# A change to a kernel

A Trainium2 kernel in raw Bass. Each change is traced through the code before it is run; then its result is given, and at the end why.

## The inputs

From the reference program:

~~~python
D_MODEL = 2048
BATCH = 1
SEQ = 512
DEPTH = 1
DEC_BATCH = 8
DEC_SEQ = 1
PAST_LEN = 512
PAGE_SIZE = 128
ATTN_HEADS = 8
ATTN_HEAD_DIM = 128
IDX_HEADS = 16
IDX_HEAD_DIM = 64
TOPK_MAX = 256
Q_BLOCK = 128
RET_HEADS = 8
RET_DK = 128
RET_DV = 128
RET_CHUNK = 128
ROPE_BASE = 10000.0
D_FF = 4 * D_MODEL
EPS = 1e-6
MIX_WIDTH = ATTN_HEADS * ATTN_HEAD_DIM + RET_HEADS * RET_DV
PROJ_SPLITS = (ATTN_HEADS * ATTN_HEAD_DIM, ATTN_HEAD_DIM, ATTN_HEAD_DIM,
               IDX_HEADS * IDX_HEAD_DIM, IDX_HEAD_DIM, IDX_HEADS,
               RET_HEADS * RET_DK, RET_HEADS * RET_DK, RET_HEADS * RET_DV, RET_HEADS * RET_DV)
PROJ_WIDTH = sum(PROJ_SPLITS)
kernel_name = 'dsa_retention_parallel_hybrid_step'
_drawn_inputs = setup_inputs
def setup_inputs(seed: int = 0) -> dict:
    key = jax.random.key(seed)
    ks = jax.random.split(key, 17)
    n_pages = PAST_LEN // PAGE_SIZE
    used = DEC_BATCH * n_pages
    n_pool = used + max(1, used // 4)
    f32 = jnp.float32
    gamma = 1.0 - jnp.exp2(-5.0 - jnp.arange(RET_HEADS, dtype=f32))
    ret_std = jnp.sqrt(1.0 / (1.0 - gamma ** 2)) * (RET_DK ** -0.5)
    page_table = jax.random.permutation(ks[6], n_pool)[:used].reshape(DEC_BATCH, n_pages).astype(jnp.int32)
    return {
        'x_prompt': jax.random.normal(ks[0], (BATCH, SEQ, D_MODEL), f32),
        'x_sample': jax.random.normal(ks[1], (DEC_BATCH, DEC_SEQ, D_MODEL), f32),
        'cache_k': jax.random.normal(ks[2], (n_pool, PAGE_SIZE, ATTN_HEAD_DIM), f32),
        'cache_v': jax.random.normal(ks[3], (n_pool, PAGE_SIZE, ATTN_HEAD_DIM), f32),
        'cache_idx_k': jax.random.normal(ks[4], (n_pool, PAGE_SIZE, IDX_HEAD_DIM), f32),
        'state_ret': jax.random.normal(ks[5], (DEC_BATCH, RET_HEADS, RET_DK, RET_DV), f32) * ret_std[None, :, None, None],
        'page_table': page_table,
        'norm1_g': 1.0 + 0.02 * jax.random.normal(ks[7], (D_MODEL,), f32),
        'w_in': jax.random.normal(ks[8], (D_MODEL, PROJ_WIDTH), f32) * (D_MODEL ** -0.5),
        'idx_k_norm_g': 1.0 + 0.02 * jax.random.normal(ks[9], (IDX_HEAD_DIM,), f32),
        'idx_k_norm_b': 0.02 * jax.random.normal(ks[10], (IDX_HEAD_DIM,), f32),
        'w_out': jax.random.normal(ks[11], (MIX_WIDTH, D_MODEL), f32) * (MIX_WIDTH ** -0.5),
        'norm2_g': 1.0 + 0.02 * jax.random.normal(ks[12], (D_MODEL,), f32),
        'w_up': jax.random.normal(ks[13], (D_MODEL, D_FF), f32) * (D_MODEL ** -0.5),
        'w_down': jax.random.normal(ks[14], (D_FF, D_MODEL), f32) * (D_FF ** -0.5),
        'final_norm_g': 1.0 + 0.02 * jax.random.normal(ks[15], (D_MODEL,), f32),
    }
def setup_inputs(seed=0):
    import zlib
    import numpy as np
    out = dict(_drawn_inputs(seed))
    spreads = {}
    factors = {'norm2_g': 3.364, 'final_norm_g': 2.733}
    for name, (base, spread) in spreads.items():
        noise = np.random.default_rng([zlib.crc32(name.encode()), seed]).standard_normal(out[name].shape)
        drawn = base * np.exp(spread * noise) if base else spread * noise
        out[name] = __import__('jax').numpy.asarray(drawn.astype(out[name].dtype))
    for name, factor in factors.items():
        out[name] = (out[name] * factor).astype(out[name].dtype)
    return out
~~~

## The kernel

This version passes the check below. Parts that the changes do not touch are left out, as marked.

~~~python
from contextlib import ExitStack, contextmanager
import concourse.bass as bass
from concourse import mybir
P = 128
D = 2048
KT = D // P
NP_, NS = 512, 8
T = NP_ + NS
HT = T // 2
QB = NP_ // P
NH = 8
IH, ID = 16, 64
# ... lines 13 to 48 left out
class Chain:
# ... lines 50 to 62 left out
    def loop(self, count, per):
        at, n = self.at, self.n
        with self.eng.Fori(0, count) as i:
            self.at, self.n = at + i * per, n
            yield i
            assert self.n - n == per, f"{self.n - n} steps in a round, not {per}"
        self.at, self.n = at, n + count * per
def build(nc, x_prompt, x_sample, cache_k, cache_v, cache_idx_k, state_ret, page_table, norm1_g, w_in,
# ... lines 71 to 73 left out
    with ctx:
# ... lines 75 to 79 left out
        a_hi = at("a_hi", 0, [P, KT, T], F32R)
        a_lo = at("a_lo", 33280, [P, KT, T], F32R)
# ... lines 82 to 85 left out
        mix = at("mix", M0, [P, KT, T])
# ... lines 87 to 92 left out
        qa = at("qa", R0 + 16640, [P, NH, T])
# ... lines 94 to 104 left out
        rq = at("rq", R0, [P, T])
        rk = at("rk", R0 + 2080, [P, T])
        rv = at("rv", R0 + 4160, [P, T])
# ... lines 108 to 115 left out
        for name, shape, dt, nbytes in (
                ("rb", [P, T], F32, 2080), ("ones", [P, P], F32, 512), ("gcol", [P, 48], F32, 192),
                ("st", [P, 88], F32, 352), ("const", [P, 376], F32, 1504), ("kt", [P, T], F32, 2080),
# ... lines 119 to 124 left out
        rb, ones, gcol, st, const, kt, vtok, vs, kit, wi, am, pt_i = small.values()
# ... lines 126 to 193 left out
        zeta, gamma = const[:, 256:288].rearrange("p (k h) -> p k h", h=NH), const[:, 288:296]
# ... lines 195 to 214 left out
        def done(n):
# ... lines 216 to 284 left out
        (s_t1h, s_t1p, s_t1, s_xb, s_n2, s_n2m, s_n2v, s_n2s, s_nf, s_nfm, s_nfv, s_nfs, s_yt,
         s_yx, s_ye, s_out, s_rn, s_chain) = (
# ... lines 287 to 306 left out
        def _(sp):
# ... lines 308 to 352 left out
            with sp.Fori(0, NH) as i:
# ... lines 354 to 394 left out
            sp.wait_ge(s_rst, 16 * NH + 16)
            sp.wait_ge(s_rso, 16 * NH + 16)
            sp.wait_ge(s_head, NH + 1)
# ... lines 398 to 407 left out
            def load_hidden(c, s):
                if c == 0:
# ... lines 410 to 412 left out
                    else:
                        sp.wait_ge(s_used, done(SLOTS * (UP_GROUPS - 1) + (0, 0, 0, 1, 1, 2, 3)[s]))
                elif c == 1:
                    sp.wait_ge(s_used, done(SLOTS * UP_GROUPS - 1))
                    if s in (4, 5):
                        sp.wait_ge(s_hid, 32 * UP_GROUPS)
                    elif s == 6:
                        sp.wait_ge(s_hcl, UP_GROUPS)
                else:
                    last = UP_GROUPS + DOWN_GROUPS * (c - 1) - 1
                    sp.wait_ge(s_used, done(SLOTS * last + s))
# ... lines 424 to 431 left out
            for g in range(GROUPS):
# ... lines 433 to 437 left out
                elif UP_GROUPS < g < GROUPS - 1:
# ... lines 439 to 461 left out
                    c, gg = divmod(g - UP_GROUPS, DOWN_GROUPS)
                    if c + 1 < CHUNKS:
                        for s in (((0, 1), (2, 3), (4, 5), (6,)) if c else ((), (0, 1, 2), (3, 4), (5, 6)))[gg]:
                            load_hidden(c + 1, s)
            for n, (s, count, tb, half) in enumerate(PIECES):
                sp.wait_ge(s_fin[s], count)
                cols = slice(half * D // 2, (half + 1) * D // 2)
                sp.dma_start(y_p[0, tb * P:(tb + 1) * P, cols], out_t[:, tb, cols]).then_inc(s_out, 16)
            sp.wait_ge(s_fin[1], ACT_PIECES + 1)
            sp.dma_start(y_s.rearrange("b o d -> (b o) d"), out_s[:, :]).then_inc(s_out, 16)
            sp.wait_ge(s_out, 16 * (2 * QB + 1))
        @block.gpsimd
        def _(pool):
            def low(n, four_i=0, cols=P):
                slot, raw = n % RING, n % 2
                pool.wait_ge(s_hi, four_i + n + 1)
                pool.wait_ge(s_raw[raw], 8 * four_i + 16 * (n // 2 + 1))
                for part in (slice(0, 4), slice(4, 8)):
                    last = nc.gpsimd.tensor_tensor(w_lo[:, slot, part, 0:cols], w_raw[:, raw, part, 0:cols],
                                                   w_hi[:, slot, part, 0:cols].bitcast(F32), ALU.subtract)
                last.then_inc(s_lo, 1)
            def low_units(first, last):
                with pool.Fori(0, (last - first) // RING) as i:
                    for u in range(RING):
                        low(first + u, 4 * i)
# ... lines 487 to 493 stand in the diff
            for n in range(unit_of(TILE_OUT) + 4, UNITS):
                low(n)
            def low_slot(g, s, which):
                b, count = blk_of(g, which)
                n = SLOTS * g + s
                pool.wait_ge(s_hi, done(n))
                pool.wait_ge(s_blk[b], count)
                if s == S_W7:
                    pool.wait_ge(s_sum, summed(g, S_W7))
                for part in (slice(0, 4), slice(4, 8)):
                    last = nc.gpsimd.tensor_tensor(w_lo[:, ring(n), part, :], raw[:, b, part, :],
                                                   w_hi[:, ring(n), part, :].bitcast(F32), ALU.subtract)
                last.then_inc(s_lo, 1)
            low_slot(0, 0, "22")
            low_slot(0, 2, "11")
            for g in range(GROUPS):
                low_slot(g, 3, "12")
                low_slot(g, 6, "21")
                if g + 1 < GROUPS:
                    low_slot(g + 1, 0, "22")
                    low_slot(g + 1, 2, "11")
        @block.tensor
        def _(pe):
            def unit(n, slot, hi, lo, out, first, last, k0=0, cols=P, ready=None):
                pe.wait_ge(s_lo, n + 1)
                for k in range(8):
                    if ready:
                        ready(k0 + k)
                    for half in range(2):
                        for part, (w, a) in enumerate(((w_hi, hi), (w_hi, lo), (w_lo, hi))):
                            last_mm = nc.tensor.matmul(
                                out[:, half, :], w[:, slot, k, 0:cols], a[:, k0 + k, half * HT:(half + 1) * HT],
                                start=(first and k == 0 and part == 0), stop=(last and k == 7 and part == 2))
                return last_mm
            def tile(m, m_static, n, base_unit, cols=P, ready=None, between=None):
                out = pair(m_static % 2)[0:cols]
                if m_static >= 2:
                    pe.wait_ge(s_evac, m - 1)
                a = unit(n, base_unit % RING, a_hi, a_lo, out, True, False, 0, cols, ready)
                a.then_inc(s_used, 1)
                if between:
                    between()
                b = unit(n + 1, (base_unit + 1) % RING, a_hi, a_lo, out, False, True, 8, cols, ready)
                b.then_inc(s_used, 1)
# ... lines 538 to 547 stand in the diff
                return nc.tensor.transpose(out, x, ident[0:n, 0:n])
            def mm(out, lhsT, rhs, start=True, stop=True):
                return nc.tensor.matmul(out, lhsT, rhs, start=start, stop=stop, skip_group_check=True)
            pe.wait_ge(s_cst, 16)
            pe.wait_ge(s_xs, 16)
            for f in range(KT):
                last = turn(G[:, 0, f * NS:(f + 1) * NS], xs_in[:, f * P:(f + 1) * P], NS)
            last.then_inc(s_xt, 1)
            pe.wait_ge(s_gr, 48)
            turn(G[:, 1, 0:48], graw[:, :], 48).then_inc(s_gt, 1)
            def turn_x(half, tb):
                pe.wait_ge(s_xh[half][tb], 16)
                for q in range(2 * half, 2 * half + 2):
                    e = 8 * half + 2 * tb + q % 2
                    if e >= 4:
                        pe.wait_ge(s_xr, e - 2)
                    for r in range(4):
                        last = turn(B[:, e % 4, r * P:(r + 1) * P], x_in[:, tb, (4 * q + r) * P:(4 * q + r + 1) * P], P)
                    last.then_inc(s_xt, 1)
            for tb in range(QB):
                turn_x(0, tb)
            turn_x(1, 0)
            turn_x(1, 1)
            def x_split_and_turns(k):
                if k in (1, 2):
# ... lines 573 to 600 left out
            qi_tile(0, between=lambda: turn_tokens(kt, P, 0, 2))
            qi_tile(1, between=turn_kiwi)
# ... lines 603 to 607 left out
            qi_tile(7, between=turn_index_keys)
# ... lines 609 to 674 left out
            tile(TILE_VA, TILE_VA, unit_of(TILE_VA), unit_of(TILE_VA), between=turn_sample_probs)
            pe.wait_ge(s_xd, TAKEN0)
            pe.wait_ge(s_pv, 16 * NS * PAGES)
            for b in range(NS):
                for g in range(PAGES):
                    mm(B[:, 0, NH * b:NH * b + NH], vpages[:, PAGES * b + g, :], pt_s[:, g, NH * b:NH * b + NH],
# ... lines 681 to 684 left out
            with pe.Fori(0, NH) as i:
                m0, n0 = TILE_HEAD + 4 * i, unit_of(TILE_HEAD) + 8 * i
                e0 = 24 * i
                def head_tile(u, between=None):
                    tile(m0 + u, TILE_HEAD + u, n0 + 2 * u, unit_of(TILE_HEAD) + 2 * u, between=between)
# ... lines 690 to 692 left out
                def values_and_scores():
# ... lines 694 to 696 left out
                    for k in range(QB):
                        last = turn(B[:, x, k * P:(k + 1) * P], rv[:, k * P:(k + 1) * P], P)
                    last.then_inc(s_xp, 1)
                    turn(B[0:NS, fill(1), 0:P], rv[:, NP_:T], P).then_inc(s_xp, 1)
# ... lines 701 to 704 left out
                def output_and_decay():
# ... lines 706 to 713 left out
                    for k in range(QB):
                        last = mm(B[:, x, k * P:(k + 1) * P], rk[:, k * P:(k + 1) * P], rq[:, k * P:(k + 1) * P])
                    last.then_inc(s_xp, 1)
                    x = fill(12)
                    for k in range(QB):
                        last = turn(B[:, x, k * P:(k + 1) * P], rk[:, k * P:(k + 1) * P], P)
                    last.then_inc(s_xp, 1)
                    turn(B[0:NS, fill(13), 0:P], rk[:, NP_:T], P).then_inc(s_xp, 1)
                head_tile(0)
                head_tile(1, between=values_and_scores)
# ... lines 724 to 731 left out
                head_tile(3, between=output_and_decay)
# ... lines 733 to 746 left out
                for b in range(NS):
                    last = mm(B[:, x, b:b + 1], rs[:, b, :], rq[:, NP_ + b:NP_ + b + 1])
                last.then_inc(s_xp, 1)
                for n, cols in enumerate((slice(0, NP_), slice(NP_, T))):
                    pe.wait_ge(s_sq, 2 * i + 1 + n)
                    mm(B[:, fill(22 + n), 0:cols.stop - cols.start], ones[:, :], rv[:, cols]).then_inc(s_xp, 1)
            for n, (t, half) in enumerate(((0, 0), (1, 0), (0, 1), (1, 1))):
# ... lines 754 to 756 left out
                unit(n, n % RING, a_hi, a_lo, pair((TILE_OUT + t) % 2), half == 0, half == 1, 8 * half,
# ... lines 758 to 761 left out
            for n, (t, half) in enumerate(((14, 0), (15, 0), (14, 1), (15, 1))):
# ... lines 763 to 765 left out
                unit(n, n % RING, a_hi, a_lo, pair((TILE_OUT + t) % 2), half == 0, half == 1, 8 * half
# ... lines 767 to 811 left out
            def up(g):
                a, x = 3, 4
                split = (pair_split, pair_split, block_split(1, 4), block_split(2, 5), block_split(3, 6), None, None)
                for s in range(SLOTS):
# ... lines 816 to 818 left out
                    elif s == 2 and g:
                        pe.wait_ge(s_td, taken_dve(g - 1, "A3"))
                    elif s == 3:
                        pe.wait_ge(s_ta, taken_act(g, "Y"))
                    elif s == 4:
                        pe.wait_ge(s_ta, taken_act(g, "A1"))
                    elif s == 6:
                        pe.wait_ge(s_ta, taken_act(g, "A2"))
                    if g == 0:
                        if s == 5:
                            pe.wait_ge(s_bld, 7)
                        elif s == 6:
# ... lines 831 to 853 left out
            def down(g):
                c, gg = divmod(g - UP_GROUPS, DOWN_GROUPS)
                for s in range(SLOTS):
# ... lines 857 to 861 left out
                    elif s == 1 and g == UP_GROUPS:
                        pe.wait_ge(s_td, taken_dve(g - 1, "A3"))
                    elif s == 2:
                        pe.wait_ge(s_td, taken_dve(g - 1, "A3"))
                    elif s == 3:
                        pe.wait_ge(s_td, taken_dve(g, "Y"))
                    elif s == 4:
                        pe.wait_ge(s_td, taken_dve(g, "A1"))
                    elif s == 6:
# ... lines 871 to 897 left out
            for n, x in enumerate((sqe[:, 1, :], sqe[:, 0, :], ssum[:, :])):
                if n == 0:
                    pe.wait_ge(s_nf, 1)
                elif n == 1:
# ... lines 902 to 911 left out
        def _(act):
# ... lines 913 to 922 left out
            def token_squares(nth, tb, half):
# ... lines 924 to 928 left out
                act_fn(B[0:n, 2:4, :].rearrange("p a b -> p (a b)") if nth > 5 else
                       G[0:n, 2:4, :].rearrange("p a b -> p (a b)"), x, ACT.Square,
                       accum_out=st[0:n, 5 * half + tb:5 * half + tb + 1]).then_inc(s_ssq, 1)
# ... lines 932 to 938 left out
            for f in range(KT):
# ... lines 940 to 944 left out
                act_fn(a_hi[:, f, :], xr[:, f, :], ACT.Identity, scale=g1[:, f:f + 1]).then_inc(s_a0h, 1)
# ... lines 946 to 949 left out
            act_fn(st[:, 10:15], st[:, 5:10], ACT.Sqrt).then_inc(s_sqrt, 1)
# ... lines 951 to 962 left out
            act_fn(st[:, 10:15], st[:, 5:10], ACT.Sqrt).then_inc(s_lns, 1)
# ... lines 964 to 991 left out
            act_fn(p_s[:, :], p_s[:, :], ACT.Exp, bias=st[0:64, 42:43], accum_out=st[0:64, 43:44]).then_inc(s_exps, 1)
# ... lines 993 to 997 left out
            def mixed(first, last):
                for k in range(first, last):
                    nc.scalar.copy(a_hi[:, k, :], mix[:, k, :]).then_inc(s_t1h, 1)
            def act_head(i, last=False):
                base, i8 = unit_of(TILE_HEAD) + 4, 8 * i
                def swap(m, p):
                    act.wait_ge(s_used, 2 * m + 2)
                    for low, high_ in ((0, 64), (64, 0)):
                        ins = nc.scalar.copy(halves(t2[low:low + 64, :]), G[high_:high_ + 64, 2 * p:2 * p + 2, 0:HT])
                    ins.then_inc(s_swap, 1)
                high(base, i8)
                high(base + 1, i8)
                for b in range(QB):
                    act.wait_ge(s_nm, 4 * i + b + 1)
                    n = slice(QOFF[b], QOFF[b] + P * (b + 1))
                    act_fn(p_h[:, n], p_h[:, n], ACT.Exp, bias=st[:, 25 + b:26 + b],
                           accum_out=st[:, 29 + b:30 + b]).then_inc(s_exp, 1)
                high(base + 2, i8)
                high(base + 3, i8)
                swap(TILE_HEAD + 1 + 4 * i, (TILE_HEAD + 1) % 2)
                high(base + 4, i8)
                high(base + 5, i8)
                act.wait_ge(s_rq, i + 1)
                swap(TILE_HEAD + 2 + 4 * i, TILE_HEAD % 2)
                high(base + 6, i8)
                high(base + 7, i8)
# ... lines 1024 to 1044 stand in the diff
            def h2_scaled(j, u):
                act.wait_ge(s_evac, TILE_OUT + 2 * j + u + 1)
                if u == 0 and j:
                    act.wait_ge(s_tl4, j)
                ins = act_fn(hx[:, u, :], xr[:, 2 * j + u, :], ACT.Identity, scale=g2[:, 2 * j + u:2 * j + u + 1])
                if u:
                    ins.then_inc(s_hx, 1)
# ... lines 1052 to 1059 stand in the diff
                if j < 7:
                    act.wait_ge(s_n2, 2 * j + 3)
                else:
                    act.wait_ge(s_sqx, 2)
                for u in range(2):
                    x = xr[:, 2 * j + u, :]
                    ins = act_fn(x, x, ACT.Identity, scale=g2[:, 2 * j + u:2 * j + u + 1])
                ins.then_inc(s_h2, 1)
            def high_slot(g, s, which=None):
                n = SLOTS * g + s
                act.wait_ge(s_used, done(n - RING))
                if which:
                    b, count = blk_of(g, which)
                    act.wait_ge(s_blk[b], count)
                    if s == S_W7:
                        act.wait_ge(s_sum, summed(g, S_W7))
                    x = raw[:, b, :, :]
                else:
                    act.wait_ge(s_sum, summed(g, s))
                    x = weight_sum(g).rearrange("p (k c) -> p k c", c=P)
                nc.scalar.copy(w_hi[:, ring(n), :, :], x).then_inc(s_hi, 1)
            for j in range(8):
                if j < 7:
                    for u in range(4):
                        high(unit_of(TILE_OUT) + 4 + 4 * j + u)
# ... lines 1085 to 1114 left out
            act.wait_ge(s_used, done(1))
# ... lines 1116 to 1165 left out
            def next_slots(g):
                start_sum(g + 1)
                high_slot(g + 1, 0, "22")
                if is_up(g):
                    act.wait_ge(s_used, done(SLOTS * g + 4))
# ... lines 1171 to 1173 left out
                if g == 0:
                    act.wait_ge(s_n2v, 1)
                    act_fn(st[:, 75:80], st[:, 70:75], ACT.Sqrt).then_inc(s_n2s, 1)
# ... lines 1177 to 1194 left out
            def window(g):
# ... lines 1196 to 1202 left out
                elif prev_up:
# ... lines 1204 to 1206 left out
                elif g:
                    high_slot(g, 4)
                if is_up(g) and g:
                    if g == 1:
                        act.wait_ge(s_rel, 1)
                    act.wait_ge(s_used, done(SLOTS * g + 1))
                    act_fn(hb[:, 2:4, :], Z[:, 4:6, 0:HT], ACT.Identity, scale=-1.0).then_inc(s_ta, 1)
                if g == 1:
                    hidden_squared(0)
                    act.wait_ge(s_used, done(SLOTS * g + 2))
                    nc.scalar.copy(hb[:, 0, :], Z[:, 3, 0:HT]).then_inc(s_ta, 1)
                if g == 0:
                    high_slot(g, 4)
                    block_high(x22_hi[:, :, :], blocks[:, 1, :, HT:T])
                    act.wait_ge(s_used, done(SLOTS * g + 2))
# ... lines 1222 to 1229 left out
                if is_up(g) and g > 1:
                    act.wait_ge(s_used, done(SLOTS * g + 2))
# ... lines 1232 to 1240 left out
                    squared(0)
                    squared(1)
            for g in range(TAIL_GROUP + 1):
                window(g)
            for g in range(TAIL_GROUP + 1, GROUPS):
                tail_window(g)
            rows_of(KT - 4)
            rows_of(KT - 3)
            act.wait_ge(s_lo, lo_pool(GROUPS - 1, S_W7))
            act.wait_ge(s_sum, summed(GROUPS - 1, S_W3))
            act.wait_ge(s_end, 1)
            act_fn(sqe[:, 0, :], xr[:, KT - 2, :], ACT.Square).then_inc(s_sqf, 1)
            rows_of(KT - 2)
            act.wait_ge(s_nfv, 1)
            act_fn(st[:, 75:80], st[:, 70:75], ACT.Sqrt).then_inc(s_nfs, 1)
            rows_of(KT - 1)
            act.wait_ge(s_rn, 1)
            act.wait_ge(s_ye, KT)
            for s, _, tb, half in PIECES:
                if s == 1:
                    x = out_t[:, tb, half * D // 2:(half + 1) * D // 2]
                    act_fn(x, x, ACT.Identity, scale=st[:, 75 + tb:76 + tb]).then_inc(s_fin[1], 1)
            act_fn(out_s[:, :], out_s[:, :], ACT.Identity, scale=st[0:NS, 79:80]).then_inc(s_fin[1], 1)
        @block.vector
# ... lines 1265 to 1272 stand in the diff
                ins = v.tensor_tensor(y, y, t, ALU.mult)
                if done:
                    ins.then_inc(done, 1)
                else:
                    step(ins)
            step(v.memset(ones[:, :], 1.0))
            v.memset(st[:, :], 1.0).then_inc(s_set, 1)
            dve.wait_ge(s_xt, 1)
            v.tensor_copy(xr[:, :, NP_:T], G[:, 0, 0:KT * NS].rearrange("p (f n) -> p f n", n=NS)).then_inc(s_xr, 1)
            dve.wait_ge(s_gt, 1)
            v.tensor_copy(gcol[:, :], G[:, 1, 0:48]).then_inc(s_gc, 1)
            def x_turned(e):
                half, tb, q = e // 8, e % 8 // 2, e // 8 * 2 + e % 2
                dve.wait_ge(s_xt, e + 2)
                v.tensor_copy(xr[:, 4 * q:4 * q + 4, tb * P:(tb + 1) * P],
                              B[:, e % 4, :].rearrange("p (f n) -> p f n", n=P)).then_inc(s_xr, 1)
            for e in range(8):
                x_turned(e)
            dve.wait_ge(s_gc, 1)
            for f in range(KT):
                for e in {1: (8, 9, 10, 11), 2: (12, 13), 3: (14, 15)}.get(f, ()):
                    x_turned(e)
                dve.wait_ge(s_a0h, f + 1)
                v.scalar_tensor_tensor(out=a_lo[:, f, :], in0=xr[:, f, :], scalar=g1[:, f:f + 1],
                                       in1=a_hi[:, f, :].bitcast(F32), op0=ALU.mult, op1=ALU.subtract).then_inc(s_a0, 1)
            dve.wait_ge(s_ssq, 10)
            step(v.tensor_tensor(st[:, 5:10], st[:, 0:5], st[:, 5:10], ALU.add))
            v.tensor_scalar(st[:, 5:10], st[:, 5:10], 1.0 / D, EPS, ALU.mult, ALU.add).then_inc(s_var, 1)
            dve.wait_ge(s_sqrt, 1)
            newton(st[:, 10:15], st[:, 5:10], st[:, 15:20])
            dve.wait_ge(s_cst, 16)
            for tb in range(5):
                last = v.tensor_scalar(rdiag[:, tb, :], ident, st[:, 10 + tb:11 + tb], None, ALU.mult)
# ... lines 1306 to 1330 left out
            ki, mu, var, y5, t5 = ki5[:, :, 0:ID], st[:, 20:25], st[:, 5:10], st[:, 10:15], st[:, 15:20]
# ... lines 1332 to 1341 left out
            step(v.tensor_tensor(xc[:, :, :], ki, spread(mu), ALU.subtract))
            step(v.tensor_tensor(sq5[:, :, :], xc[:, :, :], xc[:, :, :], ALU.mult))
            step(v.tensor_reduce(var, sq5[:, :, :], X, ALU.add))
            step(v.tensor_scalar(var, var, 1.0 / ID, EPS, ALU.mult, ALU.add))
            last = v.tensor_copy(t5, var)
            last.then_inc(s_lnv, 1)
            dve.wait_ge(s_lns, 1)
            newton(y5, var, t5)
# ... lines 1350 to 1420 left out
            with step.loop(4, 4 * 4 * 2) as i:
                def take(*blocks):
                    done = {}
                    for r in range(TOPK // 8 // 4):
                        for find in (True, False):
                            for n, scores in enumerate(blocks):
                                m8 = st[0:scores.shape[0], 48 + 8 * n:56 + 8 * n]
                                if n in done:
                                    step.wait(done[n])
                                    v.tensor_copy(st[:, 65 + n:66 + n], st[:, 64:65])
                                done[n] = step.mark(v.max(m8, scores) if find else
                                                    v.match_replace(scores, m8, scores, TAKEN))
                    step.wait(done[1])
                    v.tensor_copy(st[:, 66:67], st[:, 64:65])
# ... lines 1435 to 1439 left out
            v.tensor_copy(qam[:, :].rearrange("p (b x) -> p b x", x=72)[:, :, 0:NH],
# ... lines 1441 to 1452 left out
            v.tensor_reduce(st[0:64, 42:43], p_s[:, :], X, ALU.max, negate=True).then_inc(s_nms, 1)
            dve.wait_ge(s_exps, 1)
            step(v.reciprocal(st[0:64, 44:45], st[0:64, 43:44]))
            v.tensor_scalar(p_s[:, :], p_s[:, :], st[0:64, 44:45], None, ALU.mult).then_inc(s_ps, 1)
            dve.wait_ge(s_ps, 1)
            v.tensor_scalar(diag_s[:, :], ident[0:64, 0:64], p_s[:, CL:CL + 1], None, ALU.mult).then_inc(s_dg, 1)
            dve.wait_ge(s_apt, 1)
            v.tensor_copy(pt_s[:, :, :], B[:, 0, 0:256].rearrange("p (k n) -> p k n", n=64)).then_inc(s_xd, 1)
            dve.wait_ge(s_apt, 2)
            v.tensor_copy(pown_s[:, :], B[0:NS, 1, 0:64]).then_inc(s_xd, 1)
            scaled(halves(vt[:, :]), TILE_VA, TILE_VA % 2)
            dve.wait_ge(s_y, 5)
            v.tensor_copy(vtok[:, :, :], B[:, 2, :].rearrange("p (k d) -> p k d", d=P)).then_inc(s_yd, 1)
            dve.wait_ge(s_y, 6)
            v.tensor_copy(vs[:, :], B[0:NS, 3, 0:P]).then_inc(s_yd, 1)
            dve.wait_ge(s_so, 1)
            o_pages, o_own = (B[:, b, 0:64].rearrange("p (b h) -> p h b", h=NH) for b in range(2))
            step(v.tensor_copy(mix[:, 0:NH, NP_:T], o_pages))
            v.tensor_tensor(mix[:, 0:NH, NP_:T], o_own, mix[:, 0:NH, NP_:T], ALU.add).then_inc(s_head, 1)
            def split_thirds(out, x, parts):
                hi = out[0:NS, :]
                step(v.tensor_copy(hi, x))
                for r, part in list(zip(THIRDS, parts))[1:]:
                    dst = out[r:r + NS, :]
                    last = v.tensor_copy(dst, x) if part == "hi" else v.tensor_tensor(dst, x, hi.bitcast(F32), ALU.subtract)
# ... lines 1478 to 1484 stand in the diff
                    return e % 4
                def rotate(out, m, p, s_out, nth, c):
                    dve.wait_ge(s_used, 2 * m + 2)
                    dve.wait_ge(s_swap, 2 * i + nth)
                    v.scalar_tensor_tensor(out=halves(out), in0=pair(p), scalar=c, in1=halves(cs[:, 0, :]),
                                           op0=ALU.mult, op1=ALU.mult)
                    v.scalar_tensor_tensor(out=t2[:, :], in0=t2[:, :], scalar=c, in1=cs[:, 1, :],
                                           op0=ALU.mult, op1=ALU.mult).then_inc(s_evac, 1)
                    dve.wait_ge(s_evac, m + 1)
                    v.tensor_tensor(out, out, t2[:, :], ALU.add).then_inc(s_out, 1)
                v.tensor_copy(st[:, 37:41], zeta[:, :, one(i)].rearrange("p k o -> p (k o)"))
                step(v.tensor_copy(st[:, 41:42], gamma[:, one(i)]))
                v.tensor_copy(qc[:, :], row(qa, i)[:, 0:NP_]).then_inc(s_qc, 1)
                scaled(halves(rv[:, :]), m0, TILE_HEAD % 2)
                v.tensor_copy(vtok_r[:, :, :], B[:, full(0), :].rearrange("p (k d) -> p k d", d=P)).then_inc(s_xd, 1)
                split_thirds(vs_tok, B[0:NS, full(1), 0:P], ("hi", "lo", "hi")).then_inc(s_xd, 1)
                for b in range(QB):
                    n = slice(QOFF[b], QOFF[b] + P * (b + 1))
                    x = full(2 + b)
                    v.scalar_tensor_tensor(out=p_h[:, n], in0=B[:, x, 0:P * (b + 1)], scalar=scale,
                                           in1=cmask if b == 0 else am[:, b - 1, 0:P * (b + 1)],
                                           op0=ALU.mult, op1=ALU.add).then_inc(s_xd, 1)
                    dve.wait_ge(s_xd, e0 + TAKEN0 + b + 3)
                    v.tensor_reduce(st[:, 25 + b:26 + b], p_h[:, n], X, ALU.max, negate=True).then_inc(s_nm, 1)
                for b in range(QB):
                    n = slice(QOFF[b], QOFF[b] + P * (b + 1))
                    dve.wait_ge(s_exp, 4 * i + b + 1)
                    step(v.reciprocal(st[:, 33 + b:34 + b], st[:, 29 + b:30 + b]))
                    last = v.tensor_scalar(p_h[:, n], p_h[:, n], st[:, 33 + b:34 + b], None, ALU.mult)
                last.then_inc(s_pn, 1)
                rotate(rq[:, :], m0 + 1, (TILE_HEAD + 1) % 2, s_rq, 1, 1.0)
# ... lines 1516 to 1518 left out
                rotate(rk[:, :], m0 + 2, TILE_HEAD % 2, s_rk, 2, P ** -0.5)
                v.tensor_copy(row(mix, i)[:, 0:NP_], B[:, full(10), :]).then_inc(s_xd, 1)
                dve.wait_ge(s_dh, 32 * i + 32)
                v.tensor_tensor(sd_h[:, :].rearrange("p (k n) -> p k n", n=P),
                                B[:, full(11), :].rearrange("p (k n) -> p k n", n=P),
                                dh[:, :].unsqueeze(1).to_broadcast([P, QB, P]), ALU.mult).then_inc(s_xd, 1)
                dve.wait_ge(s_rst, 16 * i + 16)
                v.tensor_scalar(ktok[:, :, :], B[:, full(12), :].rearrange("p (k d) -> p k d", d=P),
                                st[:, 40:41], None, ALU.mult).then_inc(s_xd, 1)
                split_thirds(ks_tok, B[0:NS, full(13), 0:P], ("hi", "hi", "lo")).then_inc(s_xd, 1)
                v.tensor_tensor(qd[:, :, :], rq[:, P:NP_].rearrange("p (k n) -> p k n", n=P),
                                gq[:, :].unsqueeze(1).to_broadcast([P, QB - 1, P]), ALU.mult)
                v.tensor_tensor(vbd[:, :, :], vs_tok[:, :].bitcast(F32).unsqueeze(1).to_broadcast([K3, NS, P]),
                                ident3.unsqueeze(2).to_broadcast([K3, NS, P]), ALU.mult).then_inc(s_vbd, 1)
                scaled(halves(rg[:, :]), m0 + 3, (TILE_HEAD + 1) % 2)
                v.tensor_copy(rc[:, 0, :], B[:, full(14), 0:P]).then_inc(s_xd, 1)
                for k in range(1, QB):
                    x = full(14 + k)
                    dve.wait_ge(s_xd, e0 + TAKEN0 + 14 + k)
                    v.scalar_tensor_tensor(out=rc[:, k, :] if k < QB - 1 else rst[:, :], in0=rc[:, k - 1, :],
                                           scalar=gq[:, P - 1:P], in1=B[:, x, 0:P], op0=ALU.mult, op1=ALU.add
                                           ).then_inc(s_xd, 1)
                dve.wait_ge(s_rs, 16 * i + 16)
                for j in range(2):
                    r4 = rs[:, 4 * j:4 * j + 4, :]
                    v.scalar_tensor_tensor(out=r4, in0=r4, scalar=st[:, 41:42],
# ... lines 1545 to 1550 stand in the diff
                                    ALU.mult, ALU.add).then_inc(s_xd, 1)
# ... lines 1552 to 1566 stand in the diff
                (b22, n22), (b21, n21) = (blk_of(g, x) for x in ("22", "21"))
                dve.wait_ge(s_blk[b21], n21)
                if g:
                    dve.wait_ge(s_s22, g)
                    x = weight_sum(g)
                    v.tensor_tensor(x, x, flat(raw[:, b21, :, :]), ALU.add).then_inc(s_sum, 1)
                else:
                    dve.wait_ge(s_blk[b22], n22)
                    v.tensor_tensor(weight_sum(g), flat(raw[:, b21, :, :]), flat(raw[:, b22, :, :]), ALU.add
                                    ).then_inc(s_sum, 1)
            def sum7(g):
                (b21, n21), (b11, n11) = (blk_of(g, x) for x in ("21", "11"))
                dve.wait_ge(s_sum, summed(g, S_W5))
                dve.wait_ge(s_blk[b11], n11)
                v.tensor_tensor(flat(raw[:, b21, :, :]), flat(raw[:, b21, :, :]), flat(raw[:, b11, :, :]), ALU.add
                                ).then_inc(s_sum, 1)
            def add_block(g, s, which):
                b, count = blk_of(g, which)
                dve.wait_ge(s_blk[b], count)
                dve.wait_ge(s_ld, lo_dve(g, S_W5 if s == S_W6 else S_W6))
                x = weight_sum(g)
                v.tensor_tensor(x, x, flat(raw[:, b, :, :]), ALU.add).then_inc(s_sum, 1)
            def low_sum(g, s):
                n = SLOTS * g + s
                dve.wait_ge(s_sum, summed(g, s))
                dve.wait_ge(s_hi, done(n))
                v.tensor_tensor(flat(w_lo[:, ring(n), :, :]), weight_sum(g), flat(w_hi[:, ring(n), :, :].bitcast(F32)),
                                ALU.subtract).then_inc(s_ld, 1)
            def add_out(t):
                if t < 2:
                    n = unit_of(TILE_OUT) + 3 + t
                elif t < 14:
# ... lines 1599 to 1610 left out
            def sums_of_pair(j):
# ... lines 1612 to 1614 left out
                step(v.tensor_tensor(tt[:, 1, :], hx[:, 0, 0:HT], hx[:, 0, HT:T], ALU.subtract))
                step(v.tensor_tensor(tt[:, 0, :], tt[:, 1, :], hx[:, 1, HT:T], ALU.add))
                v.tensor_tensor(tt[:, 0, :], tt[:, 0, :], hx[:, 1, 0:HT], ALU.subtract).then_inc(s_ths, 1)
                dve.wait_ge(s_th4, j + 1)
                v.tensor_tensor(m_lo[:, :, j, :], tt[:, :, :], m_hi[:, :, j, :].bitcast(F32), ALU.subtract
                                ).then_inc(s_tl4, 1)
            def t3_of_pair(j):
                dve.wait_ge(s_h2, j + 1)
                v.tensor_tensor(xr[:, 2 * j, HT:T], xr[:, 2 * j + 1, HT:T], xr[:, 2 * j, HT:T], ALU.subtract
# ... lines 1624 to 1635 left out
            def t2_of_pairs(first, last):
                dve.wait_ge(s_t3, last)
                dve.wait_ge(s_used, SLOT0 - 2)
                v.scalar_tensor_tensor(out=t2_sum[:, first:last, :], in0=blocks[:, 0, first:last, 0:HT], scalar=-1.0,
                                       in1=blocks[:, 0, first:last, HT:T], op0=ALU.mult, op1=ALU.subtract
                                       ).then_inc(s_t2s, 1)
            def block_low(out, x, hi, n):
                dve.wait_ge(s_bh, n)
                v.tensor_tensor(out, x, hi.bitcast(F32), ALU.subtract).then_inc(s_bld, 1)
# ... lines 1645 to 1666 left out
            def take_a3(g):
                dve.wait_ge(s_used, done(SLOTS * g + 6))
                if is_up(g):
                    dve.wait_ge(s_ta, taken_act(g, "Y"))
                    x = hb[:, 2:4, :]
                    v.tensor_tensor(x, x, Z[:, 3, 0:HT].unsqueeze(1).to_broadcast([P, 2, HT]), ALU.subtract
# ... lines 1673 to 1677 left out
                v.tensor_tensor(x, x, Z[:, 0:2, 0:HT].unsqueeze(2).to_broadcast([P, 2, 2, HT]), ALU.subtract
                                ).then_inc(s_td, 1)
            def take_xy(g):
                dve.wait_ge(s_used, done(SLOTS * g + 5))
# ... lines 1682 to 1690 left out
            def take_y(g):
                gg = (g - UP_GROUPS) % DOWN_GROUPS
                dve.wait_ge(s_used, done(SLOTS * g + 1))
# ... lines 1694 to 1696 left out
                else:
                    ins = v.tensor_tensor(x, x, Z[:, 2:6, 0:HT], ALU.subtract)
# ... lines 1699 to 1704 left out
            def take_a(g, nth):
                gg = (g - UP_GROUPS) % DOWN_GROUPS
                dve.wait_ge(s_used, done(SLOTS * g + (2, 4)[nth]))
# ... lines 1708 to 1717 left out
            def hidden_sums(g):
                h = squares_of(g).rearrange("p (c n) -> p c n", c=5)
                dve.wait_ge(s_sqh, 2 * g + 2)
                v.tensor_tensor(ht[:, 0, :], h[:, 3, :], hb[:, 4, :], ALU.subtract)
                step(v.tensor_tensor(h[:, 1, :], h[:, 0, :], hb[:, 4, :], ALU.subtract))
                step(v.scalar_tensor_tensor(out=ht[:, 1, :], in0=h[:, 0, :], scalar=-1.0, in1=ht[:, 0, :],
                                            op0=ALU.mult, op1=ALU.subtract))
                v.scalar_tensor_tensor(out=h[:, 4, :], in0=ht[:, 1, :], scalar=-1.0, in1=h[:, 2, :],
                                       op0=ALU.mult, op1=ALU.subtract).then_inc(s_comb, 1)
            def hidden_low(g):
                dve.wait_ge(s_hch, 2 * g + 1)
                v.tensor_tensor(hc_lo[:, 5:7, :], ht[:, :, :], hc_hi[:, 5:7, :].bitcast(F32), ALU.subtract)
                dve.wait_ge(s_hch, 2 * g + 2)
                v.tensor_tensor(hc_lo[:, 0:5, :].rearrange("p c n -> p (c n)"), squares_of(g),
                                hc_hi[:, 0:5, :].rearrange("p c n -> p (c n)").bitcast(F32), ALU.subtract
# ... lines 1733 to 1745 left out
            def window(g):
# ... lines 1747 to 1780 left out
                if g == 0:
                    dve.wait_ge(s_n2m, 1)
                    v.tensor_scalar(st[:, 70:74], Z[:, 0, 0:4], 1.0 / D, EPS, ALU.mult, ALU.add)
                    v.tensor_scalar(st[0:NS, 74:75], Z[0:NS, 0, 4:5], 1.0 / D, EPS, ALU.mult, ALU.add
# ... lines 1785 to 1789 left out
                if g == 0:
                    dve.wait_ge(s_n2s, 1)
                    newton(st[:, 75:80], st[:, 70:75], st[:, 80:85])
                    for tb in range(5):
                        last = v.tensor_scalar(ndiag[:, tb, :], ident, st[:, 75 + tb:76 + tb], None, ALU.mult)
# ... lines 1795 to 1826 left out
            for q, f in enumerate((KT - 2, KT - 1)):
                x = xr[:, f, :].rearrange("p (h n) -> p h n", h=2)
                if q:
                    dve.wait_ge(s_used, done(SLOTS * GROUPS - 1))
                v.tensor_tensor(x, x, Z[:, q, 0:HT].unsqueeze(1).to_broadcast([P, 2, HT]), ALU.subtract
                                ).then_inc(s_end, 1)
            dve.wait_ge(s_end, 2)
            dve.wait_ge(s_lo, lo_pool(GROUPS - 1, S_W7))
            v.tensor_tensor(sqe[:, 1, :], xr[:, KT - 1, :], xr[:, KT - 1, :], ALU.mult).then_inc(s_nf, 1)
            finished(KT - 2)
            add_final_square(KT - 4)
            dve.wait_ge(s_sqf, KT - 2)
            dve.wait_ge(s_ssq2, KT - 3)
            v.tensor_tensor(ssum[:, :], ssum[:, :], sqb[:, 1, :], ALU.add).then_inc(s_nf, 1)
            finished(KT - 1)
            dve.wait_ge(s_nfm, 1)
            parts = ((st[:, 70:74], slice(0, P), 0, 4), (st[0:NS, 74:75], slice(0, NS), 4, 5))
            for n in range(3):
                for var, rows_, c0, c1 in parts:
                    x = Z[rows_, 2, 8 * n + c0:8 * n + c1]
                    if n == 0:
                        ins = v.tensor_scalar(var, x, 1.0 / D, EPS, ALU.mult, ALU.add)
                    else:
                        ins = v.scalar_tensor_tensor(out=var, in0=x, scalar=1.0 / D, in1=var,
                                                     op0=ALU.mult, op1=ALU.add)
                if n < 2:
# ... lines 1853 to 1859 stand in the diff
                if s == 0:
                    x = out_t[:, tb, half * D // 2:(half + 1) * D // 2]
                    v.tensor_scalar(x, x, st[:, 75 + tb:76 + tb], None, ALU.mult).then_inc(s_fin[0], 1)
_INS = ['x_prompt', 'x_sample', 'cache_k', 'cache_v', 'cache_idx_k', 'state_ret', 'page_table', 'norm1_g', 'w_in',
        'idx_k_norm_g', 'idx_k_norm_b', 'w_out', 'norm2_g', 'w_up', 'w_down', 'final_norm_g']
_OUTS = [(1, 512, 2048), (8, 1, 2048), (1, 512, 128), (1, 512, 128), (1, 512, 64), (1, 8, 128, 128),
         (8, 1, 128), (8, 1, 128), (8, 1, 64), (8, 8, 128, 128)]
def shape_constants():
    import numpy as np
    lg = np.log1p(-np.exp2(-5.0 - np.arange(NH, dtype=np.float64)))
    p = np.arange(P)
    const = np.zeros((P, 376), np.float32)
    const[:, 0:P] = np.eye(P)
    const[:, P:2 * P] = np.where(p[None, :] <= p[:, None], 0.0, MASKED)
    const[:, 256:288] = np.exp((NP_ - 1.0 - (p[:, None, None] + P * np.arange(QB)[None, :, None]))
                               * lg[None, None, :]).reshape(P, 32)
    const[:, 288:296] = np.exp(lg)[None, :]
    const[0:NS, 296:360] = np.repeat(np.eye(NS), 8, axis=1)
    const[0:64, 360:368] = np.repeat(np.eye(NS), 8, axis=0)
    for r in THIRDS:
        const[r:r + NS, 368:376] = np.eye(NS)
    diff = np.arange(NP_)[None, :] - p[:, None]
    decay = np.where(diff[None] >= 0, np.exp(np.maximum(diff, 0)[None] * lg[:, None, None]), 0.0).astype(np.float32)
    inv = (np.float32(10000.0) ** (-np.arange(64, dtype=np.float32) / np.float32(64))).astype(np.float32)
    pos = np.concatenate([np.arange(NP_), np.full(NS, CL)]).astype(np.float32)
# ... lines 1885 to 1906 left out
~~~

## The check

Each version is built for the chip and then run in the instruction-level simulator with its race detector on. The run must end, and the outputs must be finite and agree with the reference within bounds. A version can fail by a data race, a semaphore race, a deadlock, NaN or inf, wrong values, a read of memory that it has not written, or a refusal by the build. The simulator fills memory that was never written with NaN and refuses most reads of bytes that still belong to an earlier tile.

## Change 1, to the kernel above

~~~diff
--- before.py
+++ after.py
@@ -487,7 +487,7 @@
             for n in range(6):
                 low(n, cols=KIWI if n in (2, 3) else P)
             low_units(6, unit_of(TILE_OUT) + 4)
-            for k in range(NH):
+            for k in range(2, NH):
                 pool.wait_ge(s_t1h, k + 1)
                 nc.gpsimd.tensor_tensor(a_lo[:, k, :], mix[:, k, :], a_hi[:, k, :].bitcast(F32), ALU.subtract
                                         ).then_inc(s_t1p, 1)
@@ -538,10 +538,12 @@
             def x_split(k):
                 pe.wait_ge(s_a0, k + 1)
             def mixed_split(k):
-                if k < NH:
-                    pe.wait_ge(s_t1p, k + 1)
+                if k < 2:
+                    pe.wait_ge(s_t1, k + 1)
+                elif k < NH:
+                    pe.wait_ge(s_t1p, k - 1)
                 else:
-                    pe.wait_ge(s_t1, k + 1 - NH)
+                    pe.wait_ge(s_t1, k + 3 - NH)
             def h2_split(k):
                 pe.wait_ge(s_t2, k + 1)
             def turn(out, x, n):
@@ -1024,21 +1026,23 @@
                 act.wait_ge(s_evac, TILE_HEAD + 4 * i + 4)
                 act_fn(t2[:, :], rg[:, :], ACT.Tanh, scale=0.5).then_inc(s_th, 1)
                 if last:
-                    mixed(0, 4)
+                    mixed(0, 5)
                 act.wait_ge(s_xd, 24 * i + TAKEN0 + 21)
                 act_fn(rv[:, 0:NP_], ro[:, 0:NP_], ACT.Square).then_inc(s_sq, 1)
+                if last:
+                    mixed(5, 6)
                 act.wait_ge(s_xd, 24 * i + TAKEN0 + 22)
                 act_fn(rv[:, NP_:T], ro[:, NP_:T], ACT.Square).then_inc(s_sq, 1)
                 act.dma_start(rs_p[0, one(i), :, :].rearrange("a d e -> (a d) e"), rst[:, :]).then_inc(s_rst, 16)
                 act.dma_start(rs_s[:, one(i), :, :].rearrange("b a d e -> d (b a) e"), rs[:, :, :]).then_inc(s_rso, 16)
                 if last:
-                    mixed(4, 5)
+                    mixed(6, 10)
                 act.wait_ge(s_xd, 24 * i + TAKEN0 + 24)
                 act_fn(rk[:, :], rv[:, :], ACT.Sqrt).then_inc(s_hs, 1)
             with act.Fori(0, NH - 1) as i:
                 act_head(i)
             act_head(NH - 1, last=True)
-            mixed(5, KT - 1)
+            mixed(10, KT - 1)
             act.wait_ge(s_head, NH + 1)
             mixed(KT - 1, KT)
             act.dma_start(xr[:, :, :], xt_dram).then_inc(s_xb, 16)
@@ -1052,8 +1056,8 @@
             def pair_high(j):
                 act.wait_ge(s_ths, j + 1)
                 if j == 0:
-                    act.wait_ge(s_t1p, NH)
-                    act.wait_ge(s_t1, NH)
+                    act.wait_ge(s_t1p, NH - 2)
+                    act.wait_ge(s_t1, NH + 2)
                 nc.scalar.copy(m_hi[:, :, j, :], tt[:, :, :]).then_inc(s_th4, 1)
             def h2_kept(j):
                 act.wait_ge(s_kept[j % 2], 16 * (j // 2 + 1))
@@ -1265,8 +1269,10 @@
         def _(dve):
             v = nc.vector
             step = Chain(dve, s_chain)
-            def newton(y, var, t, done=None):
+            def newton(y, var, t, between=None, done=None):
                 step(v.reciprocal(y, y))
+                if between:
+                    between()
                 step(v.tensor_tensor(t, var, y, ALU.mult))
                 step(v.tensor_tensor(t, t, y, ALU.mult))
                 step(v.tensor_scalar(t, t, -0.5, 1.5, ALU.mult, ALU.add))
@@ -1478,7 +1484,11 @@
                 return last
             v.memset(ks_tok[:, :].bitcast(F32), 0.0)
             step(v.memset(vs_tok[:, :].bitcast(F32), 0.0))
-            with step.loop(NH, 14) as i:
+            def mixed_low(k):
+                dve.wait_ge(s_t1h, k + 1)
+                v.tensor_tensor(a_lo[:, k, :], mix[:, k, :], a_hi[:, k, :].bitcast(F32), ALU.subtract
+                                ).then_inc(s_t1, 1)
+            def dve_head(i, final=False):
                 m0, e0 = TILE_HEAD + 4 * i, 24 * i
                 def full(e):
                     dve.wait_ge(s_xp, e0 + e + 1)
@@ -1545,6 +1555,9 @@
                                            in1=B[:, full(18 + j), :].rearrange("p (b e) -> p b e", e=P),
                                            op0=ALU.mult, op1=ALU.add).then_inc(s_xd, 1)
                 v.tensor_copy(ro[:, 0:NP_], B[:, full(20), :]).then_inc(s_xd, 1)
+                if final:
+                    mixed_low(0)
+                    mixed_low(1)
                 v.tensor_copy(ro[:, NP_:T], B[:, full(21), 0:NS]).then_inc(s_xd, 1)
                 for n, cols in enumerate((slice(0, NP_), slice(NP_, T))):
                     v.tensor_scalar(rv[:, cols], B[:, full(22 + n), 0:cols.stop - cols.start], 1.0 / P, EPS,
@@ -1552,15 +1565,18 @@
                 dve.wait_ge(s_th, i + 1)
                 step(v.scalar_tensor_tensor(out=rg[:, :], in0=t2[:, :], scalar=1.0, in1=rg[:, :],
                                             op0=ALU.add, op1=ALU.mult))
+                if final:
+                    mixed_low(8)
+                    mixed_low(9)
                 dve.wait_ge(s_hs, i + 1)
-                newton(rk[:, :], rv[:, :], rq[:, :])
+                newton(rk[:, :], rv[:, :], rq[:, :], lambda: [mixed_low(k) for k in range(10, KT - 1)] if final else None)
                 step(v.tensor_tensor(rk[:, :], rk[:, :], ro[:, :], ALU.mult))
                 v.scalar_tensor_tensor(out=row(mix, i + NH), in0=rk[:, :], scalar=0.5, in1=rg[:, :],
                                        op0=ALU.mult, op1=ALU.mult).then_inc(s_head, 1)
-            for k in range(NH, KT):
-                dve.wait_ge(s_t1h, k + 1)
-                v.tensor_tensor(a_lo[:, k, :], mix[:, k, :], a_hi[:, k, :].bitcast(F32), ALU.subtract
-                                ).then_inc(s_t1, 1)
+            with step.loop(NH - 1, 14) as i:
+                dve_head(i)
+            dve_head(NH - 1, final=True)
+            mixed_low(KT - 1)
             v.memset(ssum[:, :], 0.0).then_inc(s_n2, 1)
             dve.wait_ge(s_xb, 16)
             def sum5(g):
@@ -1853,7 +1869,7 @@
                     step(ins)
             ins.then_inc(s_nfv, 1)
             dve.wait_ge(s_nfs, 1)
-            newton(st[:, 75:80], st[:, 70:75], st[:, 80:85], s_rn)
+            newton(st[:, 75:80], st[:, 70:75], st[:, 80:85], done=s_rn)
             dve.wait_ge(s_rn, 1)
             dve.wait_ge(s_ye, KT)
             for s, _, tb, half in PIECES:
~~~

### Trace

1. The hunks in order.
   - Pool: the low-part loop for `a_lo[:, k, :]` runs k = 2..7; `s_t1p` ends at 6.
   - PE: `mixed_split` maps k<2 to `s_t1`, 2..7 to `s_t1p`, 8..15 to `s_t1`.
   - ACT: `mixed` is cut 0..4, 5, 6..9, 10..14, 15; it touches `mix`, `a_hi`, `s_t1h`.
   - ACT `pair_high`: waits become `s_t1p` 6 and `s_t1` 10.
   - DVE `newton`: gains `between` ahead of `done`.
   - DVE: the head loop becomes `dve_head(i, final)`, seven looped rounds and one unrolled; `mixed_low` is placed inside the last head.
   - DVE: the last `newton` passes `done=s_rn`.

2. Pool counts. Rows 2,3,..,7 wait `s_t1h` 3,4,..,8 and raise `s_t1p` to 1,2,..,6. PE asks `k - 1`: row 2 asks 1, row 4 asks 3, row 7 asks 6. These match.

3. DVE counts. Program order is `mixed_low(0)`, `(1)`, `(8)`, `(9)`, 10..14, then `mixed_low(KT - 1)`. `s_t1` goes 1, 2, 3, 4, 5..9, 10. PE asks `k + 1` for rows 0 and 1 (1, 2), and `k + 3 - NH`: row 8 asks 3, row 9 asks 4, row 14 asks 9, row 15 asks 10. Each value means the right row. The Trainium skill's PSUM page states that VectorE's queue is strict FIFO, and every printed `s_t1` increment is on that queue, so no other increment can stand in.

4. `pair_high(0)` asks `s_t1p` 6 and `s_t1` 10, exactly the totals. Both were 8 before, so the set of sixteen low parts is still complete at that point. Other users of the two semaphores may be in left-out lines; none is printed.

5. Can ACT and DVE wait on each other in the last head (i = 7)?
   - ACT: Tanh after `s_evac`, rows 0..4 (`s_t1h` 5), wait `s_xd` +21, square, row 5 (6), wait `s_xd` +22, square, two DMA issues, rows 6..9 (10), wait `s_xd` +24, Sqrt raising `s_hs`, then rows 10..14 (15).
   - DVE: copy of `full(20)` raises +21, then `mixed_low(0)` and `(1)` need `s_t1h` 1 and 2. ACT gives these before it looks at +21, needing only `s_evac` from `scaled(halves(rg...), m0 + 3, ...)`, earlier on DVE. No cycle.
   - DVE then copies `full(21)`, raising +22, and the two variance ops raise up to +24. PE's `fill(22 + n)` matmuls need `s_sq`, which ACT raises after +21 and +22.
   - `mixed_low(8)` and `(9)` need `s_t1h` 9 and 10. ACT copies rows 6..9 ahead of its +24 wait, and needs only +22, already given. No cycle.
   - DVE waits `s_hs`; ACT needs +24, issued before `mixed_low(8)`. Then the reciprocal, and rows 10..14 need `s_t1h` 11..15, from `mixed(10, KT - 1)` after `act_head`, which needs nothing further. Row 15: ACT waits `s_head` NH+1 = 9, raised by the last head's final DVE instruction, and `mixed_low(15)` follows that.
   The chain runs to its end.

6. Does Pool or PE enter a cycle? Pool reaches row 2 after `low_units(6, unit_of(TILE_OUT) + 4)`; the last units need `high(base + 6..7, i8)`, issued by ACT before Tanh. PE leaves its head loop after `fill(23)`, which needs `s_sq`. Neither DVE nor ACT waits there for Pool rows 2..7 to finish. Closed.

7. Is `a_hi` overwritten while projections read it? The first `mixed` copy is still behind `s_evac` at `TILE_HEAD + 4*7 + 4`, the evacuation of the last head tile, hence past all of its matmuls. Rows 4..9 move earlier but remain after that wait. `a_lo` rows are written only after `s_t1h`, so after the same point. PE's remaining head work uses `rs`, `rq`, `ones`, `rv` and other head buffers, not `a_hi` or `a_lo`. No conflict.

8. Are the `mix` rows complete when read earlier?
   - Row 7's prompt columns are written at `full(10)` of head 7; ACT now copies it after +22, a later count.
   - Rows 8 and 9 come from heads 0 and 1, many heads back.
   - Row 14 is head 6's output; ACT copies it after head 7's +24.
   - Row 5 comes from head 5 and is read in head 7.
   - DVE's own reads of rows 0 and 1: their prompt columns raised `s_xd` in heads 0 and 1, and `dve.wait_ge(s_xd, e0 + TAKEN0 + 14 + k)` in the same head lies beyond that. Their decode columns carry `s_head`'s first increment; ACT's copy comes behind head 7's `s_evac`, and `mixed_low` waits on `s_t1h` from that copy.
   Data are complete in each case.

9. Do the inserted instructions break a same-engine dependence? The page on VectorE says its flush does not make a read-after-write safe. `mixed_low` reads `mix` and `a_hi` and writes `a_lo`; neighbours touch `ro`, `rv`, `rg`, `rk`, `rq`, `t2`. In `newton`, `step(v.reciprocal(y, y))` stands before `between`, and the next op reads `y` still behind that step. The inserted ops take no `step`, so 14 per head is unchanged.

10. Chain values. `loop(NH - 1, 14)` leaves `at` and `n` advanced by 98, and the unrolled eighth head adds 14: 112 in all, the same as eight rounds. The assertion holds for one traced round with `final` false: the lambda returns None and emits nothing.

11. Python scope. `lambda: [...] if final else None` parses as a conditional body. Other printed `newton` calls use three arguments, and the one with `s_rn` is now by keyword. Names assigned in `dve_head`, such as `last`, `x`, `n`, are assigned before use. Does an integer i serve `one(i)`? ACT already uses `one(i)` with NH - 1. `row` is defined in left-out lines, and nothing printed suggests it refuses an integer.

12. New operands: fp32 SBUF subtract on VectorE with all 128 partitions, the same form as the removed loop. No PSUM and no new space.

13. Later overwriting: the DMA into `xr` is issued after `s_head` 9, so the head's DVE reads of `rk`, `rv`, `rg` are done. Rows 10..14 precede that last head write in DVE's queue. `m_hi` writing remains behind `pair_high`'s full totals.

14. Weighing: no fault was found. The riskiest new access is DVE's `a_lo` row 0 write inside the last head, closed by `dve.wait_ge(s_t1h, k + 1)` behind ACT's `s_evac` wait; the riskiest wait order is rows 8 and 9 before `s_hs`, closed by `mixed(6, 10)` standing before ACT's +24 wait. The remaining doubt is left-out users of `s_t1` and `s_t1p`, and `row` with an integer. The forecast is a pass.

Verdict before the run: it passes the check (chance of passing: 86 in 100).

### Result

The version passed the check. It also gave the right result on a Trainium2 chip.

## Why change 1 passed

A near version deadlocked:

~~~text
DeadlockException: Deadlock detected!
simulate(): machine quiescent with 8 timeline(s) still parked — deadlock:
  Core 0: ACT waits for DVE, DVE waits for ACT.
  The program has branches, so an instruction said to be still to come may never run.
  Core 0: ACT is stuck at I-19121 (Activation, kernel.py:921): head_bank_taken (Sem172) is 23 and must be >= 24. DVE I-22383 (TensorCopy, kernel.py:1509) adds 1 on each pass of its loop, and DVE is stuck in that loop at I-22571; 47 more instructions would add to it.
[cut]
~~~

From that version to this one:

~~~diff
--- before.py
+++ after.py
@@ -1489,5 +1489,5 @@
                 v.tensor_tensor(a_lo[:, k, :], mix[:, k, :], a_hi[:, k, :].bitcast(F32), ALU.subtract
                                 ).then_inc(s_t1, 1)
-            def dve_head(i, last=False):
+            def dve_head(i, final=False):
                 m0, e0 = TILE_HEAD + 4 * i, 24 * i
                 def full(e):
@@ -1556,5 +1556,5 @@
                                            op0=ALU.mult, op1=ALU.add).then_inc(s_xd, 1)
                 v.tensor_copy(ro[:, 0:NP_], B[:, full(20), :]).then_inc(s_xd, 1)
-                if last:
+                if final:
                     mixed_low(0)
                     mixed_low(1)
@@ -1566,9 +1566,9 @@
                 step(v.scalar_tensor_tensor(out=rg[:, :], in0=t2[:, :], scalar=1.0, in1=rg[:, :],
                                             op0=ALU.add, op1=ALU.mult))
-                if last:
+                if final:
                     mixed_low(8)
                     mixed_low(9)
                 dve.wait_ge(s_hs, i + 1)
-                newton(rk[:, :], rv[:, :], rq[:, :], lambda: [mixed_low(k) for k in range(10, KT - 1)] if last else None)
+                newton(rk[:, :], rv[:, :], rq[:, :], lambda: [mixed_low(k) for k in range(10, KT - 1)] if final else None)
                 step(v.tensor_tensor(rk[:, :], rk[:, :], ro[:, :], ALU.mult))
                 v.scalar_tensor_tensor(out=row(mix, i + NH), in0=rk[:, :], scalar=0.5, in1=rg[:, :],
@@ -1576,5 +1576,5 @@
             with step.loop(NH - 1, 14) as i:
                 dve_head(i)
-            dve_head(NH - 1, last=True)
+            dve_head(NH - 1, final=True)
             mixed_low(KT - 1)
             v.memset(ssum[:, :], 0.0).then_inc(s_n2, 1)
~~~

`dve_head` is traced for two uses: once for the rolled rounds of `step.loop(NH - 1, 14)` and once for the final head. The low parts may be emitted only in the final head, because ACT raises `s_t1h` only under `act_head(NH - 1, last=True)` and after it. The parameter `final` keeps that true, since no printed line of the body assigns it.

The near version named the parameter `last`. The body assigns the same name, `last = v.tensor_scalar(p_h[:, n], ...)`, before the tests, so `if last:` held an instruction, and the looped rounds emitted `mixed_low(0)` too. There it waits for `s_t1h` 1, which ACT raises only in the final head.

The message fits the first round. DVE raises the semaphore at `full(20)` and then parks in `mixed_low(0)` before the copy of `full(21)`. ACT has passed `TAKEN0 + 21` and waits for `TAKEN0 + 22`: 23 against 24, if `head_bank_taken` is `s_xd` and `TAKEN0` is 2 (likely; the two printed `s_xd` increments before the heads agree). The deciding rule comes from the code: Python rebinds a parameter that the body assigns. The message shows the result.

The trace in hindsight. The forecast was right. Steps 5 and 10 decided it: in the final head every `s_t1h` count comes before the ACT wait that would block it, and the looped trace has `final` false.

Step 10 is false in a detail. Step 10 says that the loop leaves `at` and `n` advanced by 98, but `self.at, self.n = at, n + count * per` restores `at` and advances only `n`; the count of 112 steps stands. Step 11 listed `last` among the names that `dve_head` assigns, but did not ask whether the flag could be one of them, which is the risk that the near version met.

Step 6 on `fill(22 + n)`, step 7 on `scaled` and on the operands of PE's remaining head work, and step 11 on `row` rested partly on left-out lines. The pass settles the doubts about `row` with an integer and about other users of `s_t1` and `s_t1p` for this run.

To carry over. When a loop body becomes a function with a flag for its final round, check that no line of the body assigns the flag's name before the flag is tested, and that waits met only by increments of that round or after it are placed under the flag.
